# A change to a kernel

A Trainium2 kernel in Tile. Each change is traced through the code before it is run; then its result is given, and at the end why.

## The inputs

From the reference program:

~~~python
D_MODEL = 1024
BATCH = 1
SEQ = 1024
DEPTH = 2
N_MIXERS = 2
N_ATTN_LAYERS = (DEPTH + N_MIXERS - 1) // N_MIXERS
N_GMLP_LAYERS = DEPTH // N_MIXERS
HEAD_DIM = 64
N_HEADS = D_MODEL // HEAD_DIM
N_KV_HEADS = N_HEADS // 4
KV_GROUP = N_HEADS // N_KV_HEADS
Q_WIDTH = N_HEADS * HEAD_DIM
KV_WIDTH = N_KV_HEADS * HEAD_DIM
QKV_WIDTH = Q_WIDTH + 2 * KV_WIDTH
Q_BLOCK = 128
ROPE_THETA = 10000.0
ROPE_PAIRS_AXIS = HEAD_DIM // 4
GRID_W = 64
GMLP_FFN = 6 * D_MODEL
GMLP_HALF = GMLP_FFN // 2
GMLP_CHUNK = 128
GMLP_GROUPS = 16
GMLP_GROUP_WIDTH = GMLP_HALF // GMLP_GROUPS
MLP_HIDDEN = 4 * D_MODEL
N_MOD = 6
EPS = 1e-6
kernel_name = "hybrid_gqa_gmlp_adaln_encoder"
_drawn_inputs = setup_inputs
def setup_inputs(seed: int = 0) -> dict:
    key = jax.random.key(seed)
    ks = jax.random.split(key, 20)
    def nrm(k, shape, scale):
        return jax.random.normal(k, shape, jnp.float32) * scale
    return {
        "x": nrm(ks[0], (BATCH, SEQ, D_MODEL), 1.0),
        "c": nrm(ks[1], (BATCH, D_MODEL), 1.0),
        "ada_w": nrm(ks[2], (DEPTH, D_MODEL, N_MOD * D_MODEL), 0.5 * D_MODEL ** -0.5),
        "ada_b": nrm(ks[3], (DEPTH, N_MOD * D_MODEL), 0.01),
        "norm1_g": 1.0 + nrm(ks[4], (DEPTH, D_MODEL), 0.05),
        "norm2_g": 1.0 + nrm(ks[5], (DEPTH, D_MODEL), 0.05),
        "attn_w_qkv": nrm(ks[6], (N_ATTN_LAYERS, D_MODEL, QKV_WIDTH), D_MODEL ** -0.5),
        "attn_q_norm_g": 1.0 + nrm(ks[7], (N_ATTN_LAYERS, HEAD_DIM), 0.05),
        "attn_k_norm_g": 1.0 + nrm(ks[8], (N_ATTN_LAYERS, HEAD_DIM), 0.05),
        "attn_w_o": nrm(ks[9], (N_ATTN_LAYERS, Q_WIDTH, D_MODEL), Q_WIDTH ** -0.5),
        "gmlp_w_in": nrm(ks[10], (N_GMLP_LAYERS, D_MODEL, GMLP_FFN), D_MODEL ** -0.5),
        "gmlp_b_in": nrm(ks[11], (N_GMLP_LAYERS, GMLP_FFN), 0.01),
        "gmlp_ln_g": 1.0 + nrm(ks[12], (N_GMLP_LAYERS, GMLP_HALF), 0.05),
        "gmlp_ln_b": nrm(ks[13], (N_GMLP_LAYERS, GMLP_HALF), 0.01),
        "gmlp_w_s": nrm(ks[14], (N_GMLP_LAYERS, GMLP_GROUPS, GMLP_CHUNK, GMLP_CHUNK), GMLP_CHUNK ** -0.5),
        "gmlp_b_s": 1.0 + nrm(ks[15], (N_GMLP_LAYERS, GMLP_GROUPS, GMLP_CHUNK), 0.05),
        "gmlp_w_out": nrm(ks[16], (N_GMLP_LAYERS, GMLP_HALF, D_MODEL), GMLP_HALF ** -0.5),
        "mlp_w_in": nrm(ks[17], (DEPTH, D_MODEL, MLP_HIDDEN), D_MODEL ** -0.5),
        "mlp_w_out": nrm(ks[18], (DEPTH, MLP_HIDDEN, D_MODEL), MLP_HIDDEN ** -0.5),
    }
def setup_inputs(seed=0):
    import zlib
    import numpy as np
    out = dict(_drawn_inputs(seed))
    spreads = {}
    factors = {'norm1_g': 3.169,
     'attn_q_norm_g': 8.0,
     'attn_k_norm_g': 8.0,
     'gmlp_b_in': 8.0,
     'gmlp_ln_g': 5.684,
     'gmlp_ln_b': 48.039,
     'gmlp_b_s': 5.513}
    for name, (base, spread) in spreads.items():
        noise = np.random.default_rng([zlib.crc32(name.encode()), seed]).standard_normal(out[name].shape)
        drawn = base * np.exp(spread * noise) if base else spread * noise
        out[name] = __import__('jax').numpy.asarray(drawn.astype(out[name].dtype))
    for name, factor in factors.items():
        out[name] = (out[name] * factor).astype(out[name].dtype)
    return out
~~~

## The kernel

This version passes the check below. Parts that the changes do not touch are left out, as marked.

~~~python
import math
from contextlib import ExitStack
import numpy as np
import concourse.bass as bass
import concourse.tile as tile
from concourse import mybir
from concourse._compat import with_exitstack
from concourse.masks import make_identity
F32 = mybir.dt.float32
F32R = mybir.dt.float32r
AF = mybir.ActivationFunctionType
ALU = mybir.AluOpType
AX = mybir.AxisListType
PSUM = bass.MemoryType.PSUM
P = 128
D = 1024
KT = 8
# ... lines 18 to 23 left out
CB = 512
INS = (
    "xT", "cond", "ada", "ada_b", "ng", "wqkv", "qkg", "wo", "wu", "wv", "bu", "bv",
    "lng", "lnb", "ws", "bs", "wgo", "wi", "wm", "rope", "sel",
)
@with_exitstack
def encoder_kernel(ctx: ExitStack, tc: tile.TileContext, t: dict, out: bass.AP):
    nc = tc.nc
    V, S, G, T = nc.vector, nc.scalar, nc.gpsimd, nc.tensor
    const = ctx.enter_context(tc.tile_pool(name="const", bufs=1))
    small = ctx.enter_context(tc.tile_pool(name="small", bufs=3))
    mem = ctx.enter_context(tc.tile_pool(name="mem", bufs=1))
    uid = [0]
    def nm(s):
        uid[0] += 1
        return f"{s}_{uid[0]}"
    def pin(ins):
        tc.keep_in_program_order(ins)
    def slot(dt=F32, shape=(P, 512)):
        return mem.tile(list(shape), dt, tag="t", name=nm("t"), bufs=SLOTS["t"])
    def xslot(dt=F32):
        return mem.tile([P, 512], dt, tag="x", name=nm("x"), bufs=SLOTS["x"])
    part = {}
    def cut(n):
# ... lines 48 to 50 left out
        part.update(es=es, n=n, pool=es.enter_context(tc.tile_pool(name=nm("part"), bufs=1)))
    def cwide(dt=F32, shape=(1024,)):
        return part["pool"].tile([P] + list(shape), dt, tag="c", name=nm("c"), bufs=4)
    def cslot(dt=F32):
        return part["pool"].tile([P, 512], dt, tag="c", name=nm("c"), bufs=8)
    def wide(tag, dt=F32, shape=(1024,)):
        if tag == "c":
            return cwide(dt, shape)
        return mem.tile([P] + list(shape), dt, tag=tag, name=nm(tag), bufs=SLOTS[tag])
    def f32(ap):
        return ap.bitcast(F32)
    ident = const.tile([P, P], F32, name="ident")
    make_identity(nc, ident)
    identr = const.tile([P, P], F32R, name="identr")
    V.tensor_copy(identr, ident)
    ones = const.tile([P, P], F32, name="ones")
    V.memset(ones, 1.0)
    epst = const.tile([P, 1], F32, name="epst")
# ... lines 69 to 79 stand in the diff
        raw = wide("w", F32, shape)
        src = t[key[0]]
        for i in key[1:]:
            src = src[i]
        nc.sync.dma_start(raw, src)
        hi = wide("s", F32R, shape)
        lo = wide("s", F32R, shape)
        S.copy(hi, raw)
        G.tensor_tensor(lo, raw, f32(hi), ALU.subtract)
        issued.append((key, hi, lo))
    used = [0]
    def load_w(*key):
        i = used[0]
        used[0] += 1
        while len(issued) < min(i + 1 + AHEAD, len(plan)):
            issue_w()
        k, hi, lo = issued[i]
        issued[i] = None
        assert k == key, (k, key)
        return hi, lo
    mod = const.tile([P, 2, 6, KT], F32, name="mod")
    adab = const.tile([P, 2, 6, KT], F32, name="adab")
    ng = const.tile([P, 2, 2, KT], F32, name="ng")
    amod = const.tile([P, 2, 2, KT], F32, name="amod")
    cond = []
    def load_cond(tile_):
        cond[:] = [tile_]
        nc.sync.dma_start(tile_, t["cond"].broadcast_to([P, D]))
    def silu_cond():
        S.activation(cond[0], cond[0], AF.Silu)
    def mod_load(layer, j, k, tag="w", pool_eng=False, late=True):
        raw = wide(tag)
        ld = nc.sync.dma_start(raw, t["ada"][layer, j * KT + k])
        if tag == "w":
            pin(ld)
        acc = mod[:, layer, j, k : k + 1]
        if pool_eng:
            G.tensor_tensor(raw, raw, cond[0], ALU.mult)
            S.activation(raw, raw, AF.Identity, accum_out=acc)
            S.activation(acc, acc, AF.Identity, bias=adab[:, layer, j, k : k + 1])
        else:
            ins = V.scalar_tensor_tensor(raw, raw, 1.0, cond[0], ALU.mult, ALU.mult, accum_out=acc)
            if late:
                pin(ins)
            V.tensor_tensor(acc, acc, adab[:, layer, j, k : k + 1], ALU.add)
    def mod_scale(layer, which, k):
        V.scalar_tensor_tensor(amod[:, layer, which, k : k + 1], mod[:, layer, 3 * which + 1, k : k + 1],
                               1.0, ng[:, layer, which, k : k + 1], ALU.add, ALU.mult)
    pending = [(0, j, k) for j in (2, 4, 3, 5) for k in range(KT)]
    pending += [(1, j, k) for j in (1, 0, 2, 4, 3, 5) for k in range(KT)]
    def mods(n, pool_eng=False, tag="w"):
        for _ in range(min(n, len(pending))):
            layer, j, k = pending.pop(0)
            mod_load(layer, j, k, tag, pool_eng)
            if j in (1, 4):
                mod_scale(layer, j // 3, k)
# ... lines 136 to 147 left out
    class SquareSum:
        def __init__(self):
            self.acc = None
        def add(self, xk):
            sq = slot()
            S.activation(sq, xk, AF.Square)
            if self.acc is None:
                self.acc = sq
            else:
                V.tensor_tensor(self.acc, self.acc, sq, ALU.add)
    def norm_rstd(sqs, bank):
        return norm_rb(norm_ss(sqs, bank), bank)
    def norm_ss(sqs, bank):
        acc = sqs.acc
        ps = bank("ss")[:, :4]
# ... lines 163 to 172 left out
        ps = bank("rb")
        T.matmul(ps, ones, dg, start=True, stop=True)
# ... lines 175 to 181 left out
    def norm_hl(u, layer, which, k):
        sh = mod[:, layer, 3 * which, k : k + 1]
        hi = slot(F32R)
        S.activation(hi, u, AF.Identity, bias=sh)
        lo = slot(F32R)
        V.scalar_tensor_tensor(lo, u, sh, f32(hi), ALU.add, ALU.subtract)
        return hi, lo
    def norm_apply(xt, layer, which, rb):
        us, hs = [], []
# ... lines 191 to 196 left out
    def split(src, eng=None):
        hi, lo = slot(F32R), slot(F32R)
        S.copy(hi, src)
        (eng or V).tensor_tensor(lo, src, f32(hi), ALU.subtract)
        return hi, lo
    def norm_h(xk, layer, which, k, rb, eng):
        u = slot()
        eng.tensor_tensor(u, xk, rb, ALU.mult)
        S.activation(u, u, AF.Identity, scale=amod[:, layer, which, k : k + 1],
                     bias=mod[:, layer, 3 * which, k : k + 1])
# ... lines 207 to 220 left out
    def forms_b(f, xt, layer, which, rb, order):
        raw = f.pop("raw")
        src = {q: [None] * 4 for q in "345678"}
        src["4"] = [raw[kt + 4] for kt in range(4)]
        b12, b22, t3 = src["5"], src["3"], src["7"]
# ... lines 226 to 228 left out
        def forms(kt):
# ... lines 230 to 233 left out
            b11, b21 = raw.pop(kt), raw.pop(kt + 4)
# ... lines 235 to 240 left out
        def later(q):
# ... lines 242 to 245 left out
    def winograd(wsrc, npair, f, sink, first=0, hook=None):
# ... lines 247 to 262 left out
        early = len(units)
        for p in range(npair):
            units += [(q, p) for q in ("65473" if p < first else "1265473")]
        sf = {}
# ... lines 267 to 269 left out
        def prep(i):
            q, p = units[i]
            if i + TA < early:
                load_passing(*units[i + TA])
            if (q, p) in passing:
                sf[(q, p)] = split(passing.pop((q, p)))
                return
            w_ = wide("s", F32R)
            hi, lo = w_[:, :512], w_[:, 512:]
            sf[(q, p)] = hi, lo
            src = half(p, {"1": "11", "2": "12", "6": "11", "5": "21", "4": "22", "7": "22", "3": "12"}[q])
            if q == "6":
                a11, a12, a21, a22 = (half(p, c) for c in ("11", "12", "21", "22"))
                V.tensor_tensor(a21, a21, a22, ALU.add)
                V.tensor_tensor(a11, a21, a11, ALU.subtract)
                V.tensor_tensor(a12, a12, a11, ALU.subtract)
            elif q == "7":
                V.tensor_tensor(src, src, half(p, "11"), ALU.subtract)
            S.copy(hi, src)
            V.tensor_tensor(lo, src, f32(hi), ALU.subtract)
            if q == "3":
                for m in (2 * p, 2 * p + 1):
                    del raws[m]
                    load()
        c1, c3 = {}, {}
        def run(q, p):
            hi, lo = sf.pop((q, p))
            ps = (bank_y if q in "257" else bank_x)("w" + q)
            for kt in range(4):
                th, tl = f[(q, kt)]
                a = slice(kt * P, (kt + 1) * P)
                T.matmul(ps, hi[:, a], th, start=kt == 0, stop=False)
                T.matmul(ps, hi[:, a], tl, start=False, stop=False)
                T.matmul(ps, lo[:, a], th, start=False, stop=kt == 3)
            if q == "1":
                c1[p] = cslot()
                S.copy(c1[p], ps)
            elif q == "2":
                c = cslot()
                V.tensor_tensor(c, ps, c1[p], ALU.add)
                sink(c, 2 * p, 0)
            elif q == "6":
                V.tensor_tensor(c1[p], ps, c1[p], ALU.add)
            elif q == "5":
                c3[p] = cslot()
                V.tensor_tensor(c3[p], ps, c1[p], ALU.add)
            elif q == "4":
                V.tensor_tensor(c1[p], ps, c1[p], ALU.add)
            elif q == "7":
                c = c1.pop(p)
                V.tensor_tensor(c, ps, c, ALU.add)
                sink(c, 2 * p + 1, 0)
                c = cslot()
                V.tensor_tensor(c, ps, c3[p], ALU.add)
                sink(c, 2 * p + 1, 1)
            elif q == "3":
                c = c3.pop(p)
                V.tensor_tensor(c, ps, c, ALU.add)
                sink(c, 2 * p, 1)
        for _ in range(4):
# ... lines 330 to 347 left out
    p_x = ctx.enter_context(tc.tile_pool(name="p_x", bufs=4, space=PSUM))
    def bank_x(s, shape=(P, 512), dt=F32):
        return p_x.tile(list(shape), dt, tag="mm", name=nm(s))
    def bank_y(s, shape=(P, 512), dt=F32):
        return p_y.tile(list(shape), dt, tag="mm", name=nm(s))
# ... lines 353 to 361 left out
    if True:
        wq = {}
        def qkv_w(cb, kp, eng, keep=False):
            raw = wide("c", F32, (2, CB))
            nc.sync.dma_start(raw, t["wqkv"][cb, kp])
            for i in range(2):
                if not keep:
                    hi, lo = slot(F32R), slot(F32R)
                else:
                    hl = wide("s" if kp < 2 else "w", F32R)
                    hi, lo = hl[:, :CB], hl[:, CB:]
# ... lines 373 to 375 left out
        def qkv_mm(cb, kp, ps, hp):
            for i in range(2):
                k = 2 * kp + i
                wh, wl = wq[(cb, k)]
# ... lines 380 to 393 left out
        def k_copies(ps):
            raws = []
            for jj in range(2):
                raw = slot()
# ... lines 398 to 401 left out
        def q_copies(ps):
            raws = []
            for j in range(4):
                raw = slot()
# ... lines 406 to 408 left out
        def values(hf, ps):
            for j in range(4):
                v_ = slot(F32R)
# ... lines 412 to 425 left out
        def qk_rope(src, i, tt, nt=1):
# ... lines 427 to 429 left out
            dst, t2 = slot(), slot()
# ... lines 431 to 486 left out
        def first_h(kp):
            us = []
# ... lines 489 to 519 left out
        for cb, kp in ((0, 0), (0, 1), (1, 0), (0, 2), (1, 1), (0, 3), (1, 2), (1, 3)):
# ... lines 521 to 532 left out
        ps = banks(True)
# ... lines 534 to 583 left out
        ps = banks(False)
# ... lines 585 to 595 left out
    def load_sel():
        for i in range(2):
            raw, s_ = slot(F32, (32, 512)), slot(F32R, (32, 512))
# ... lines 599 to 612 left out
    def wo_prep(hf, dt):
# ... lines 614 to 617 left out
        hi, lo = slot(F32R), slot(F32R)
# ... lines 619 to 621 left out
    def wo_mm(m, halves, bank):
        wh, wl = load_w("wo", m)
        ps = {hf: bank("wo") for hf in halves}
        for hf in halves:
            for k in range(KT):
                hi, lo = on[(k, hf)]
# ... lines 628 to 630 left out
        for hf in halves:
# ... lines 632 to 634 left out
    with ExitStack() as es:
# ... lines 636 to 683 left out
        def h_stage(u, sp):
            pt, hi = u.t[sp]
            lo = slot(F32R)
            pin(V.tensor_tensor(lo, pt, f32(hi), ALU.subtract))
            u.pt.append((hi, lo))
        def v_stage(u, sp):
            if sp == 0:
                u.po = bank_x("o", (P, 256))
            hi, lo = u.pt[sp]
# ... lines 693 to 704 left out
            dst = ot[(dt, hf)][a : a + 64, (u.qq % 2) * 256 : (u.qq % 2) * 256 + 256]
            pin(S.copy(dst, u.po[b : b + 64]))
            u.fin = (dst, u.po[a : a + 64])
        def f_stage(u, _):
            dst, src = u.fin
# ... lines 710 to 731 left out
        mods(QM[11], False, "c")
# ... lines 733 to 736 left out
        deferred.append(lambda: rr2.append(q_sums(r2)))
        for j in range(4):
            deferred.append(lambda j=j: q_rope(1, 2, r2, rr2[0], (j,)))
        del hs, hs1, xs, xs1, rb, rb1, ps, pk, pq, rk, kk, kd, sq0, sq1, wq, r1
        for i in range(nu + 2):
# ... lines 742 to 748 left out
            for op in ORDER.split():
                f, w, j = op[0], int(op[1]), int(op[2])
                if f == "m":
                    if deferred and i >= DEF:
                        deferred.pop(0)()
                    elif WO_AT <= i < WO_AT + 10:
                        if i == WO_AT:
                            load_sel()
                        elif i == WO_AT + 1:
# ... lines 758 to 760 left out
                    elif MODS and (i % MODS == 1 or i >= nu):
                        mods(1, MODP)
                elif f == "q":
# ... lines 764 to 767 left out
                else:
                    u = (u0, u1, u2)[w]
                    if u and (i or f not in "se"):
                        stages[f](u, j)
            if i == nu - 1:
                x[0] = [load_x(0, k) for k in range(KT)]
            if i == nu:
                wo_mm(0, (0,), bank_x)
# ... lines 776 to 820 stand in the diff
            more(f, RW, None)
            if i == HB:
                rest.append(norm_ss(sqB, bank_y))
            elif i == HB + 1:
# ... lines 825 to 858 stand in the diff
            x[1] = [load_x(1, k) for k in range(KT)]
        for dt in PREP[m - 1]:
            wo_prep(1, dt)
        wo_mm(m, (0,), bank_y)
        mods(WOM[m])
    for m in range(4, KT):
        wo_mm(m, (0, 1), bank_y)
        mods(WOM[m])
    for m in range(4):
        wo_mm(m, (1,), bank_y)
        if m == 0:
            fA = norm_ss(sqA, bank_x)
        elif m == 1:
            fA = forms_a(x[0], 0, 1, norm_rb(fA, bank_x))
# ... lines 873 to 876 left out
    lng = const.tile([P, 24], F32, name="lng")
    lnb = const.tile([P, 24], F32, name="lnb")
    nc.sync.dma_start(bu, t["bu"])
    nc.sync.dma_start(lng, t["lng"])
    nc.sync.dma_start(lnb, t["lnb"])
    sq = {0: SquareSum(), 1: SquareSum()}
    fg = []
    def add_sq(hf, m):
        sq[hf].add(x[hf][m])
    def norm_hook(layer, which, bank):
        dg = []
        def hook(m):
            if m == HK:
                dg.append(norm_ss(sq[0], bank))
                sq[0] = SquareSum()
            elif m == HK + 2:
                fg.append(forms_a(x[0], layer, which, norm_rb(dg[0], bank)))
                more(fg[-1], RA, None)
            elif m > HK + 2:
                more(fg[-1], RO, None)
        return hook
    mlp(0, fA, sqB, add_sq, norm_hook(1, 0, bank_y))
    pieces = {}
    for ct in range(24):
        i, r = divmod(ct, 3)
        if r == 0:
            pieces[ct] = ((2 * i, 0, P),)
        elif r == 1:
            pieces[ct] = ((2 * i, 0, 64), (2 * i + 1, 64, 64))
# ... lines 906 to 913 stand in the diff
            nc.sync.dma_start(xd[hf][k], x[hf][k])
    def wino_v(f, hook):
        raws = {}
        def load(p, i, half):
            odd = p % 2
            for kp in (2 * half, 2 * half + 1):
                tag = "wc"[i ^ (odd and i != half)]
                raws[(p, i, kp)] = wide(tag)
                nc.sync.dma_start(raws[(p, i, kp)].rearrange("p (i c) -> p i c", i=2), t["wv"][2 * p + i, kp])
        def half(p, q, kt):
            i, h = int(q[0]) - 1, int(q[1]) - 1
            return raws[(p, i, 2 * h + kt // 2)][:, (kt % 2) * CB : (kt % 2 + 1) * CB]
        sf = {}
        def prep(p, q, kt):
            w_ = wide("s", F32R)
            hi, lo = w_[:, :512], w_[:, 512:]
            sf[(p, q, kt)] = hi, lo
            a11, a12, a21, a22 = (half(p, c, kt) for c in ("11", "12", "21", "22"))
            src = {"1": a11, "2": a12, "7": a11, "5": a21, "4": a22, "3": a12}.get(q)
            if q == "6":
                src = xslot()
                G.tensor_tensor(a11, a11, a21, ALU.subtract)
                (V if p else G).tensor_tensor(src, a22, a11, ALU.subtract)
                G.tensor_tensor(a12, a12, src, ALU.subtract)
            elif q == "5":
                G.tensor_tensor(a21, a21, a22, ALU.add)
            S.copy(hi, src)
            V.tensor_tensor(lo, src, f32(hi), ALU.subtract)
            if kt == 3 and p < 2 and q in "7543":
# ... lines 943 to 949 stand in the diff
        def done(p, q, ps):
            if q == "1":
                cur["b"] = [xslot(), xslot()]
                for i in range(2):
                    cb = 2 * p + i
                    nc.sync.dma_start(cur["b"][i], t["bv"][:, cb * CB : (cb + 1) * CB].broadcast_to([P, CB]))
                G.tensor_tensor(cur["b"][1], cur["b"][1], cur["b"][0], ALU.subtract)
                cur["l"] = [xslot() for _ in range(4)]
            elif q == "6":
                cur["u"] = [xslot() for _ in range(4)]
            l, u = cur["l"], cur.get("u")
            for j in range(4):
                if q == "1":
                    V.tensor_tensor(l[j], ps[j], cur["b"][0], ALU.add)
                elif q == "2":
                    c = xslot()
                    V.tensor_tensor(c, ps[j], l[j], ALU.add)
                    sink(c, 2 * p, j)
                elif q == "6":
                    V.tensor_tensor(l[j], ps[j], l[j], ALU.add)
                    G.tensor_tensor(u[j], l[j], cur["b"][1], ALU.add)
                elif q == "7":
                    V.tensor_tensor(u[j], ps[j], u[j], ALU.add)
                elif q == "5":
                    c = xslot()
                    V.tensor_tensor(c, ps[j], u[j], ALU.add)
                    V.tensor_tensor(l[j], ps[j], l[j], ALU.add)
                    sink(c, 2 * p + 1, 4 + j)
                elif q == "4":
                    V.tensor_tensor(u[j], ps[j], u[j], ALU.add)
                    sink(u[j], 2 * p + 1, j)
                elif q == "3":
                    V.tensor_tensor(l[j], ps[j], l[j], ALU.add)
                    sink(l[j], 2 * p, 4 + j)
# ... lines 984 to 986 left out
        for u_ in units[:LAV]:
            prep(*u_)
        for i, (p, q, kt) in enumerate(units):
            if i + LAV < len(units):
                prep(*units[i + LAV])
            if kt == 0:
                bank = (bank_x, bank_y)[(i // 4) % 2]
                ps = [bank("v") for _ in range(4)]
            hi, lo = sf.pop((p, q, kt))
            if i in (0, 4):
                more(f, 0, 4 - i)
            th, tl = f[(q, kt)]
            for j in range(4):
                a = slice(j * P, (j + 1) * P)
                T.matmul(ps[j], th[:, a], hi, start=kt == 0, stop=False)
                T.matmul(ps[j], th[:, a], lo, start=False, stop=False)
                T.matmul(ps[j], tl[:, a], hi, start=False, stop=kt == 3)
            if kt == 3:
                done(p, q, ps)
            if hook:
                hook(i)
            for _ in range(min(len(stats), 2 if i > SD else 0)):
# ... lines 1009 to 1037 stand in the diff
            more(f, RW, None)
            if i == HBV:
                spill(0)
                rest.append(norm_ss(sqB, bank_y))
            elif i == HBV + 1:
                rest[:] = forms_b(f, x[1], 1, 0, norm_rb(rest[0], bank_y), "7543")
            elif i > HBV and rest and (i <= HBV + 5 or i % 2):
                rest.pop(0)()
                if len(rest) == 4:
                    spill(1)
        cut(4)
        wino_v(f, at)
        cut(8)
        mv = small.tile([P, 8, 2], F32, tag="mv", name=nm("mv"), bufs=1)
        for j in range(8):
            V.bn_aggr(mv[:, j], st[:, j].rearrange("p a b -> p (a b)"))
        ms = small.tile([P, 8], F32, tag="ms", name=nm("ms"))
        V.tensor_scalar(ms, mv[:, :, 1], EPS, None, ALU.add)
# ... lines 1056 to 1132 stand in the diff
    def store(hf, m):
        nc.sync.dma_start(out[m * P : (m + 1) * P, hf * HALF : (hf + 1) * HALF], x[hf][m])
    mlp(1, fg[1], sq[1], store, None)
    part["es"].close()
SLOTS = {"t": 58, "x": 16, "w": 4, "s": 5}
AHEAD = 1
LA = 3
LAV = 3
HA = 3
# ... lines 1142 to 1147 stand in the diff
HBV = 2
WO_AT = 54
MODS = 16
DEF = 0
RA = 2
RO = 1
RQ = 3
RW = 2
# ... lines 1156 to 1165 left out
def _pack(inp):
    a = {k: np.ascontiguousarray(v) for k, v in inp.items()}
    t = {}
    t["xT"] = a["x"][0].T
    t["cond"] = a["c"]
    t["ada"] = a["ada_w"].transpose(0, 2, 1).reshape(2, 48, P, D)
    t["ada_b"] = a["ada_b"].reshape(2, 6, KT, P).transpose(0, 3, 1, 2)
    t["ng"] = np.stack([a["norm1_g"], a["norm2_g"]], 1).reshape(2, 2, KT, P).transpose(0, 3, 1, 2)
    perm = np.concatenate([np.arange(0, HD, 2), np.arange(1, HD, 2)])
    hp = (np.arange(20)[:, None] * HD + perm[None]).reshape(-1)
# ... lines 1176 to 1178 left out
    t["wqkv"] = w.reshape(4, 2, P, 3, CB).transpose(3, 0, 2, 1, 4)
    sw = np.concatenate([perm[32:], perm[:32]])
    gq, gk = a["attn_q_norm_g"][0], a["attn_k_norm_g"][0]
    t["qkg"] = np.stack([np.stack([gq[perm], gq[sw]]), np.stack([gk[perm], gk[sw]])])
    t["wo"] = a["attn_w_o"][0].reshape(KT, P, KT, P).transpose(2, 1, 0, 3)
    gw = a["gmlp_w_in"][0]
    t["wu"] = gw[:, :3072].reshape(KT, P, 24, P).transpose(2, 1, 0, 3)
    t["wv"] = gw[:, 3072:].reshape(4, 2, P, 6, CB).transpose(3, 0, 2, 1, 4)
    t["bu"] = a["gmlp_b_in"][0, :3072].reshape(24, P).T
    t["bv"] = a["gmlp_b_in"][:, 3072:]
    t["lng"] = a["gmlp_ln_g"][0].reshape(24, P).T
# ... lines 1190 to 1198 stand in the diff
    inv = (10000.0 ** (-np.arange(16, dtype=np.float32) / np.float32(16))).astype(np.float32)
    ang = np.concatenate([row[:, None] * inv, col[:, None] * inv], -1).astype(np.float64)
    cos, sin = np.cos(ang), np.sin(ang)
    rope = np.stack([np.concatenate([cos, cos], -1), np.concatenate([-sin, sin], -1)]).astype(np.float32)
    t["rope"] = rope.reshape(2, 8, P, HD).transpose(0, 2, 1, 3).reshape(2, P, 512)
    sel = np.zeros((32, KT, P), np.float32)
    for dt in range(KT):
        for m in range(P):
            sel[2 * dt + m // 64, dt, m] = 1.0
            sel[16 + 2 * dt + m // 64, dt, m] = 1.0
    t["sel"] = sel.reshape(32, KT * P)
    return {k: np.ascontiguousarray(t[k]) for k in INS}
def kernel(**inputs):
# ... lines 1212 to 1224 left out
    return np.ascontiguousarray(np.asarray(got).T)[None]
~~~

## The check

Each version is built for the chip and then run in the instruction-level simulator with its race detector on. The run must end, and the outputs must be finite and agree with the reference within bounds. A version can fail by a data race, a semaphore race, a deadlock, NaN or inf, wrong values, a read of memory that it has not written, or a refusal by the build. The simulator fills memory that was never written with NaN and refuses most reads of bytes that still belong to an earlier tile. Tile gives a tile its slot at its first write; tiles of one tag take their slots in the order in which the code first writes them, while other ready work may be reordered; a deadlock over slots is found when the kernel is built.

## Change 1, to the kernel above

~~~diff
--- before.py
+++ after.py
@@ -69,11 +69,6 @@
     V.memset(epst, EPS)
     kw = (KT, P)
     plan = [(("wo", m), kw) for m in (*range(KT), *range(4))]
-    def plan_mlp(l):
-        return [(("wm", l, b, mp), (2, 4, P)) for b in (*range(8), 7) for mp in range(4)]
-    plan += plan_mlp(0)
-    plan += [(("wgo", b, mp), (2, 4, P)) for b in (*range(6), 5) for mp in range(4)]
-    plan += plan_mlp(1)
     issued = []
     def issue_w():
         key, shape = plan[len(issued)]
@@ -776,45 +771,165 @@
         del qn, kst, vt
     es_a.close()
     p_y = ctx.enter_context(tc.tile_pool(name="p_y", bufs=4, space=PSUM))
-    def out_block(wsrc, g, hid, b, halves, done=None, hook=None):
-        for mp in range(4):
-            wh, wl = load_w(*wsrc, b, mp)
+    class Out:
+        def __init__(self, wsrc, forms, nblk, gate):
+            self.wsrc, self.forms, self.nblk, self.gate = wsrc, forms, nblk, gate
+            self.n = 28 * nblk
+            self.w, self.raw, self.f, self.sf, self.acc = {}, {}, {}, {}, {}
+            todo = []
+            def at(i, fn, *args):
+                todo.append((max(i, -OUT_PRE), len(todo), fn, args))
+            for b in range(nblk):
+                for p in range(4):
+                    at(28 * b - 8 + p, self.load_w, b, "11", p)
+                    at(28 * b - 4 + p, self.load_w, b, "22", p)
+                for s in range(2):
+                    at(28 * b - 5 + 2 * s, self.load_w2, b, "12", s)
+                    at(28 * b - 2 + 2 * s, self.load_w2, b, "21", s)
+            for i in range(self.n):
+                at(i - FS - FA, self.load_f, i)
+            for i in range(self.n):
+                at(i - FS, self.split_f, i)
+                at(i - LO, self.prep, i)
+            self.todo = sorted(todo, key=lambda e: e[:2])
+        def where(self, i):
+            g, r = divmod(i, 4)
+            b, q = divmod(g, 7)
+            return b, "1264753"[q], r
+        def ahead(self, i):
+            while self.todo and self.todo[0][0] <= i:
+                _, _, fn, args = self.todo.pop(0)
+                fn(*args)
+        def load_w(self, b, c, p):
+            a = slot()
+            nc.sync.dma_start(a, self.wsrc[b, int(c[0]) - 1, int(c[1]) - 1, p // 2][:, p % 2])
+            self.w[(c, p)] = a
+        def load_w2(self, b, c, s):
+            a = wide("w", F32, (2, 512))
+            nc.sync.dma_start(a, self.wsrc[b, int(c[0]) - 1, int(c[1]) - 1, s])
             for i in range(2):
-                m = 2 * mp + i
-                ps = {hf: bank_y("out") for hf in halves}
+                self.w[(c, 2 * s + i)] = a[:, i]
+        def load_f(self, i):
+            b, q, kt = self.where(i)
+            self.raw[i] = slot()
+            nc.sync.dma_start(self.raw[i], self.forms[4 * b + kt][q])
+        def split_f(self, i):
+            self.f[i] = split(self.raw.pop(i))
+        def prep(self, i):
+            _, q, p = self.where(i)
+            a11, a12, a21, a22 = (self.w[(c, p)] for c in ("11", "12", "21", "22")) if q != "1" else \
+                (self.w[("11", p)], None, None, None)
+            if q == "2":
+                G.tensor_tensor(a21, a21, a22, ALU.add)
+            elif q == "6":
+                G.tensor_tensor(a11, a21, a11, ALU.subtract)
+            elif q == "4":
+                G.tensor_tensor(a12, a12, a11, ALU.subtract)
+            elif q == "7":
+                G.tensor_tensor(a22, a22, a11, ALU.subtract)
+            src = {"1": a11, "2": a12, "6": a11, "4": a22, "7": a22, "5": a21, "3": a12}[q]
+            w_ = wide("s", F32R)
+            hi, lo = w_[:, :512], w_[:, 512:]
+            self.sf[i] = hi, lo
+            S.copy(hi, src)
+            (G if q in OG else V).tensor_tensor(lo, src, f32(hi), ALU.subtract)
+        def run(self, hook=None, done=None):
+            later = {}
+            for i in range(self.n):
+                self.ahead(i)
+                b, q, p = self.where(i)
+                hi, lo = self.sf.pop(i)
+                ps = (bank_x, bank_y)[i % 2]("out")
                 for kt in range(4):
-                    for hf in halves:
-                        hi, lo = hid[(4 * b + kt, hf)]
-                        T.matmul(ps[hf], wh[:, i, kt], hi, start=kt == 0, stop=False)
-                        T.matmul(ps[hf], wh[:, i, kt], lo, start=False, stop=False)
-                    for hf in halves:
-                        hi, lo = hid[(4 * b + kt, hf)]
-                        T.matmul(ps[hf], wl[:, i, kt], hi, start=False, stop=kt == 3)
-                for hf in halves:
-                    V.scalar_tensor_tensor(x[hf][m], ps[hf], g[:, m : m + 1], x[hf][m], ALU.mult, ALU.add)
-                    if done:
-                        done(hf, m)
+                    th, tl = self.f[i - p + kt]
+                    a = slice(kt * P, (kt + 1) * P)
+                    T.matmul(ps, hi[:, a], th, start=kt == 0, stop=False)
+                    T.matmul(ps, hi[:, a], tl, start=False, stop=False)
+                    T.matmul(ps, lo[:, a], th, start=False, stop=kt == 3)
+                for fn in later.pop(i, ()):
+                    fn()
+                self.take(i, b, q, p, ps, done, later)
                 if hook:
-                    hook(m)
+                    hook(i)
+        def take(self, i, b, q, p, ps, done, later):
+            acc = self.acc
+            def add(hf, j, v):
+                m = 2 * p + j
+                V.scalar_tensor_tensor(x[hf][m], v, self.gate[:, m : m + 1], x[hf][m], ALU.mult, ALU.add)
+            if b < self.nblk - 1:
+                if q in "243":
+                    add(*{"2": (0, 0), "4": (0, 1), "3": (1, 0)}[q], ps)
+                elif b == 0:
+                    acc[(q, p)] = slot()
+                    S.copy(acc[(q, p)], ps)
+                else:
+                    V.tensor_tensor(acc[(q, p)], ps, acc[(q, p)], ALU.add)
+                return
+            a1, a6, a5, a7 = (acc[(c, p)] for c in "1657")
+            if q == "1":
+                G.tensor_tensor(a6, a6, a1, ALU.add)
+                add(0, 0, a1)
+                add(0, 0, ps)
+                V.tensor_tensor(a6, ps, a6, ALU.add)
+            elif q == "2":
+                add(0, 0, ps)
+                done(0, 2 * p)
+            elif q == "6":
+                V.tensor_tensor(a6, ps, a6, ALU.add)
+                G.tensor_tensor(a7, a7, a6, ALU.add)
+            elif q == "4":
+                add(0, 1, ps)
+            elif q == "7":
+                V.tensor_tensor(a7, ps, a7, ALU.add)
+                add(0, 1, a7)
+                done(0, 2 * p + 1)
+                G.tensor_tensor(a6, a6, a5, ALU.add)
+                G.tensor_tensor(a7, a7, a5, ALU.add)
+                later[i + OL] = [lambda: add(1, 0, a6), lambda: add(1, 1, a7)]
+            elif q == "5":
+                add(1, 0, ps)
+                add(1, 1, ps)
+                done(1, 2 * p + 1)
+            else:
+                add(1, 0, ps)
+                done(1, 2 * p)
+    OUT_FORMS = "1234567"
     dram = ctx.enter_context(tc.tile_pool(name="dram", bufs=1, space=bass.MemoryType.DRAM))
+    def spread(tiles, dst, spare):
+        b11, b12, b21, b22 = (tiles[a] for a in ((0, 0), (0, 1), (1, 0), (1, 1)))
+        t3 = spare()
+        G.tensor_tensor(t3, b22, b12, ALU.subtract)
+        G.tensor_tensor(b12, b12, b11, ALU.subtract)
+        G.tensor_tensor(b11, b22, b12, ALU.subtract)
+        G.tensor_tensor(b21, b21, b11, ALU.subtract)
+        return [lambda: nc.sync.dma_start(dst["7"], t3), lambda: nc.sync.dma_start(dst["5"], b12),
+                lambda: nc.sync.dma_start(dst["6"], b11), lambda: nc.sync.dma_start(dst["4"], b21)]
+    def early(q):
+        return {(0, 0): "1", (1, 0): "2", (1, 1): "3"}.get(q)
+    def forms_dram(n):
+        return [{q: dram.tile([P, 512], F32, name=nm("hf")) for q in OUT_FORMS} for _ in range(n)]
     def mlp(layer, f, sqB, done, hook):
-        hidden = [[dram.tile([P, 512], F32, name=nm("hid")) for _ in range(2)] for _ in range(32)]
+        hidden = forms_dram(16)
+        out_ = Out(t["wm"][layer], hidden, 4, mod[:, layer, 5])
         cut(8)
+        quad = {}
+        stores = []
         def sink(c, m, hf):
             S.activation(c, c, AF.Relu)
             S.activation(c, c, AF.Square)
-            nc.scalar.dma_start(hidden[m][hf], c)
-        hid = {}
-        def load_hid(kt):
-            if kt < 32:
-                for hf in range(2):
-                    raw = slot()
-                    nc.sync.dma_start(raw, hidden[kt][hf])
-                    hid[(kt, hf)] = raw
-        def split_hid(kt):
-            if kt < 32:
-                for hf in range(2):
-                    hid[(kt, hf)] = split(hid[(kt, hf)])
+            p = m // 2
+            quad[(m, hf)] = c
+            q = early((m % 2, hf))
+            if q:
+                nc.scalar.dma_start(hidden[p][q], c)
+                if q == "1" and p < FIRST:
+                    del quad[(m, hf)]
+                elif q == "2" and p < FIRST:
+                    quad[(m - 1, 0)] = cslot()
+                    nc.sync.dma_start(quad[(m - 1, 0)], hidden[p]["1"])
+            else:
+                tiles = {(j, h): quad.pop((m + j, h)) for j in range(2) for h in range(2)}
+                stores.extend(spread(tiles, hidden[p], cslot))
         n = 16 * 7
         rest = []
         def at(i):
@@ -825,34 +940,22 @@
                 rest[:] = forms_b(f, x[1], layer, 1, norm_rb(rest[0], bank_y), "5473")
             elif i > HB and rest:
                 rest.pop(0)()
-            if i == n - 6:
-                for kt in range(4):
-                    load_hid(kt)
-            elif i in (n - 5, n - 4):
-                for kt in range(2):
-                    split_hid(kt + 2 * (i - n + 5))
-            elif i == n - 3:
-                issue_w()
-                for kt in range(4, 4 + HA):
-                    load_hid(kt)
+            if stores and i % 7 > 0 and i % 7 != 6:
+                stores.pop(0)()
+            out_.ahead(i - n)
         winograd(lambda m: t["wi"][layer, m], 16, f, sink, FIRST, at)
+        while stores:
+            stores.pop(0)()
         if pending:
             cut(4)
             load_cond(cwide())
             silu_cond()
-        for b in range(7):
-            def inner(m):
-                if m % 2:
-                    split_hid(4 * b + 4 + m // 2)
-                    load_hid(4 * b + 4 + HA + m // 2)
-                if b:
-                    mods(1)
-            out_block(("wm", layer), mod[:, layer, 5], hid, b, (0, 1), None, inner)
-            for kt in range(4 * b, 4 * b + 4):
-                for hf in range(2):
-                    del hid[(kt, hf)]
-        out_block(("wm", layer), mod[:, layer, 5], hid, 7, (0,), done)
-        out_block(("wm", layer), mod[:, layer, 5], hid, 7, (1,), done, hook)
+        def at_out(i):
+            if pending and i >= MO[0] and (i - MO[0]) % MO[1] < MO[2]:
+                mods(1, False, "c")
+            if hook and i >= out_.n - 8:
+                hook(i - out_.n + 8)
+        out_.run(at_out, done)
     wo_sums(1)
     for m in range(1, 4):
         if m == 1:
@@ -906,8 +1009,7 @@
         else:
             pieces[ct] = ((2 * i + 1, 0, P),)
     xd = [[dram.tile([P, 512], F32, name=nm("xd")) for _ in range(KT)] for _ in range(2)]
-    ud = [[dram.tile([P, 512], F32, name=nm("ud")) for _ in range(2)] for _ in range(24)]
-    vd = [[dram.tile([P, 512], F32, name=nm("vd")) for _ in range(8)] for _ in range(6)]
+    vd = [[dram.tile([2, P, 2, 256], F32, name=nm("vd")) for _ in range(4)] for _ in range(6)]
     st = small.tile([P, 8, 6, 6], F32, tag="st", name="st", bufs=1)
     def spill(hf):
         for k in range(KT):
@@ -943,7 +1045,8 @@
                 load(p + 1, *{"7": (0, 0), "5": (0, 1), "4": (1, 1), "3": (1, 0)}[q])
         def sink(c, cb, tt):
             S.activation(c, c, AF.Gelu)
-            nc.scalar.dma_start(vd[cb][tt], c)
+            nc.scalar.dma_start(vd[cb][tt // 2][:, :, tt % 2].rearrange("e p c -> p e c"),
+                                c.rearrange("p (e c) -> p e c", e=2))
             stats.append(lambda: V.bn_stats(st[:, tt, cb], c))
         cur = {}
         stats = []
@@ -1009,29 +1112,24 @@
                 stats.pop(0)()
         while stats:
             stats.pop(0)()
-    ws = []
-    bt = []
-    bb = []
-    def consts_load():
-        i = len(ws)
+    ws = {}
+    bb = {}
+    bt = {}
+    def consts_load(i):
         for a, src in ((ws, t["ws"][:, i * 512 : (i + 1) * 512]),
                        (bb, t["bs"][:, i * 512 : (i + 1) * 512].broadcast_to([P, 512]))):
-            a.append(slot())
-            nc.sync.dma_start(a[-1], src)
-    def consts():
-        i = len(ws) - 1
-        while len(bt) < (6 * i + 9) // 4:
-            bt.append(slot())
+            a[i] = xslot()
+            nc.sync.dma_start(a[i], src)
+    def consts(i):
         ps = bank_y("rs")
         T.matmul(ps, ones, ws[i], start=True, stop=True)
-        for ct in range(24):
+        tiles = [xslot(), xslot()]
+        for ct in range(6 * i, 6 * i + 6):
+            bt[ct] = tiles[(ct % 6) // 4][:, (ct % 6 % 4) * P : (ct % 6 % 4 + 1) * P]
             for g, a, n in pieces[ct]:
-                if g // 4 == i:
-                    V.scalar_tensor_tensor(
-                        bt[ct // 4][a : a + n, (ct % 4) * P : (ct % 4 + 1) * P],
-                        ps[a : a + n, (g % 4) * P : (g % 4 + 1) * P], lnb[a : a + n, ct : ct + 1],
-                        bb[i][a : a + n, (g % 4) * P : (g % 4 + 1) * P], ALU.mult, ALU.add)
-        bb[i] = None
+                V.scalar_tensor_tensor(
+                    bt[ct][a : a + n], ps[a : a + n, (g % 4) * P : (g % 4 + 1) * P], lnb[a : a + n, ct : ct + 1],
+                    bb[i][a : a + n, (g % 4) * P : (g % 4 + 1) * P], ALU.mult, ALU.add)
     def gmlp(f, sqB, done, hook):
         rest = []
         def at(i):
@@ -1056,77 +1154,83 @@
         r = rsqrt_small(ms, 8)
         nmr = small.tile([P, 8], F32, tag="nmr", name=nm("nmr"))
         V.scalar_tensor_tensor(nmr, mv[:, :, 0], -1.0, r, ALU.mult, ALU.mult)
+        uv = forms_dram(12)
+        out_ = Out(t["wgo"], uv, 3, mod[:, 1, 2])
+        us, vs, mixed, stores = {}, {}, {}, []
         def sink(c, m, hf):
             S.activation(c, c, AF.Gelu, bias=bu[:, m : m + 1])
-            nc.scalar.dma_start(ud[m][hf], c)
-        vs, us, uv = {}, {}, {}
-        def load_u(b):
-            for ct in range(4 * b, 4 * b + 4):
-                for hf in range(2):
-                    us[(ct, hf)] = cslot()
-                    nc.sync.dma_start(us[(ct, hf)], ud[ct][hf])
-        def load_v(b):
+            us[(m, hf)] = c
+        def load_v(p):
+            vs[p] = []
+            for jj in range(4):
+                v_ = xslot().rearrange("p (j c) -> p j c", j=2)
+                nc.sync.dma_start(v_, vd[p // 2][jj][p % 2])
+                vs[p].append(v_)
+        def norm_v(p, j):
+            v_ = vs[p][j // 2][:, j % 2]
+            S.activation(v_, v_, AF.Identity, scale=r[:, j : j + 1], bias=nmr[:, j : j + 1])
+        def mix(ct, hf):
+            ps = bank_x("mix")
+            c0 = (ct % 2) * P
+            for j in range(4):
+                for g, a, n in pieces[ct]:
+                    T.matmul(ps[a : a + n, j * P : (j + 1) * P],
+                             vs[ct // 2][2 * hf + j // 2][:, j % 2, c0 + a : c0 + a + n],
+                             ws[g // 4][:, (g % 4) * P : (g % 4 + 1) * P], start=True, stop=True)
+            w_ = cslot()
+            V.scalar_tensor_tensor(
+                w_.rearrange("p (n q) -> p n q", n=4), ps.rearrange("p (n q) -> p n q", n=4),
+                lng[:, ct : ct + 1], bt[ct].unsqueeze(1).broadcast_to([P, 4, P]), ALU.mult, ALU.add)
+            mixed[(ct, hf)] = w_
+        def times(p, j, hf):
+            w_ = mixed[(2 * p + j, hf)]
+            (G if (j, hf) in TG else V).tensor_tensor(w_, w_, us.pop((2 * p + j, hf)), ALU.mult)
+            q = early((j, hf))
+            if q:
+                stores.append(lambda: nc.sync.dma_start(uv[p][q], w_))
+        def spread_uv(p):
+            tiles = {(j, hf): mixed.pop((2 * p + j, hf)) for j in range(2) for hf in range(2)}
+            stores.extend(spread(tiles, uv[p], xslot))
+        order = ((0, 0), (1, 0), (1, 1), (0, 1))
+        steps = []
+        def at(i, fn, *args):
+            steps.append((i, len(steps), fn, args))
+        for p in range(12):
+            i = 7 * p
+            at(i - 4 if p else -1, load_v, p)
             for j in range(8):
-                v_ = slot()
-                nc.sync.dma_start(v_, vd[b][j])
-                S.activation(v_, v_, AF.Identity, scale=r[:, j : j + 1], bias=nmr[:, j : j + 1])
-                vs[(b, j)] = v_
+                at(i - 1 + (j // 4) if p else -1, norm_v, p, j)
+            if p % 3 == 0:
+                at(i - 5 if p else -1, consts_load, p // 3)
+                at(i if p else 3, consts, p // 3)
+            for k, (j, hf) in enumerate(order):
+                at(i + 2 + k + (0 if p else 2), mix, 2 * p + j, hf)
+                at(i + ((3, 6, 6, 7)[k] if p else (6, 6, 7, 8)[k]), times, p, j, hf)
+            at(i + (8 if p else 9), spread_uv, p)
+        steps.sort(key=lambda e: e[:2])
+        def upto(i):
+            while steps and steps[0][0] <= i:
+                _, _, fn, args = steps.pop(0)
+                fn(*args)
         n = 12 * 7
         def at_u(i):
-            if i == 0:
-                for hf in range(2):
-                    for k in range(KT):
-                        x[hf][k] = xslot()
-                        nc.sync.dma_start(x[hf][k], xd[hf][k])
-            elif i == n - 6:
-                load_v(0)
-            elif i == n - 5:
-                consts_load()
-            elif i == n - 3:
-                load_u(0)
-                issue_w()
-                consts()
-            elif i == n - 2:
-                mix(0)
-            elif i == n - 1:
-                mix(1)
-        def mix(ct):
-            b, c0 = ct // 4, (ct % 4) * P
-            for hf in range(2):
-                ps = bank_x("mix")
-                for j in range(4):
-                    for g, a, n in pieces[ct]:
-                        T.matmul(ps[a : a + n, j * P : (j + 1) * P], vs[(b, 4 * hf + j)][:, c0 + a : c0 + a + n],
-                                 ws[g // 4][:, (g % 4) * P : (g % 4 + 1) * P], start=True, stop=True)
-                w_ = slot()
-                V.scalar_tensor_tensor(
-                    w_.rearrange("p (n q) -> p n q", n=4), ps.rearrange("p (n q) -> p n q", n=4),
-                    lng[:, ct : ct + 1],
-                    bt[b][:, c0 : c0 + P].unsqueeze(1).broadcast_to([P, 4, P]), ALU.mult, ALU.add)
-                V.tensor_tensor(w_, w_, us[(ct, hf)], ALU.mult)
-                uv[(ct, hf)] = split(w_)
+            upto(i)
+            if stores:
+                stores.pop(0)()
+            out_.ahead(i - n)
+        upto(-1)
         winograd(lambda m: t["wu"][m], 12, f, sink, 0, at_u)
-        mix(2)
-        mix(3)
-        load_v(1)
-        load_u(1)
-        for b in range(5):
-            def inner(m):
-                if (b, m) in ((0, 0), (1, 2), (3, 0)):
-                    consts_load()
-                elif (b, m) in ((0, 2), (1, 6), (3, 2)):
-                    consts()
-                if m % 2:
-                    mix(4 * b + 4 + m // 2)
-                if m == 7 and b < 4:
-                    load_v(b + 2)
-                    load_u(b + 2)
-            out_block(("wgo",), mod[:, 1, 2], uv, b, (0, 1), None, inner)
-            for ct in range(4 * b, 4 * b + 4):
-                for hf in range(2):
-                    del uv[(ct, hf)]
-        out_block(("wgo",), mod[:, 1, 2], uv, 5, (0,), done)
-        out_block(("wgo",), mod[:, 1, 2], uv, 5, (1,), done, hook)
+        upto(n + 9)
+        while stores:
+            stores.pop(0)()
+        for hf in range(2):
+            for k in (0, 2, 4, 6, 1, 3, 5, 7):
+                x[hf][k] = xslot()
+                nc.sync.dma_start(x[hf][k], xd[hf][k])
+        def at_out(i):
+            if i >= out_.n - 8:
+                hook(i - out_.n + 8)
+        out_.run(at_out, done)
     sqB = sq[1]
     sq[1] = SquareSum()
     gmlp(fg[0], sqB, add_sq, norm_hook(1, 1, bank_y))
@@ -1142,6 +1246,14 @@
 SD = 9
 TA = 3
 FIRST = 6
+OUT_PRE = 6
+FS = 5
+FA = 3
+LO = 3
+OL = 2
+OG = ""
+TG = ((0, 0), (1, 0), (1, 1), (0, 1))
+MO = (8, 2, 1)
 RB = 6
 HK = 0
 HB = 2
@@ -1190,9 +1302,11 @@
     t["lnb"] = a["gmlp_ln_b"][0].reshape(24, P).T
     t["ws"] = a["gmlp_w_s"][0].transpose(2, 0, 1).reshape(P, 2048)
     t["bs"] = a["gmlp_b_s"].reshape(1, 2048)
-    t["wgo"] = a["gmlp_w_out"][0].reshape(6, 4, P, 4, 2, P).transpose(0, 3, 2, 4, 1, 5)
+    t["wgo"] = a["gmlp_w_out"][0].reshape(3, 4, 2, P, 2, 2, 2, P).transpose(0, 6, 2, 4, 3, 5, 1, 7).reshape(
+        3, 2, 2, 2, P, 2, CB)
     t["wi"] = a["mlp_w_in"].reshape(2, KT, P, 32, P).transpose(0, 3, 2, 1, 4)
-    t["wm"] = a["mlp_w_out"].reshape(2, 8, 4, P, 4, 2, P).transpose(0, 1, 4, 3, 5, 2, 6)
+    t["wm"] = a["mlp_w_out"].reshape(2, 4, 4, 2, P, 2, 2, 2, P).transpose(0, 1, 7, 3, 5, 4, 6, 2, 8).reshape(
+        2, 4, 2, 2, 2, P, 2, CB)
     pos = np.arange(SEQ)
     row = (pos // 64 - 8).astype(np.float32)
     col = (pos % 64 - 32).astype(np.float32)
~~~

### Trace

1. The hunks in order.
- Hunk 1: `plan` keeps only the 12 `wo` entries, so tags "w" and "s" lose the `wm`/`wgo` prefetch.
- Hunk 2: `out_block` becomes class `Out` (tags "t", "w", "s"; banks of `bank_x` and `bank_y`). `spread`, `early` and `forms_dram` are new. The `sink` of `mlp` now keeps tiles of tag "c" in `quad`.
- Hunk 3: the hook of `mlp` pops `stores` and calls `out_.ahead(i - n)`; `at_out` issues `mods(1, False, "c")`.
- Hunks 4 and 5: `ud` goes, and `vd` gets shape [2, P, 2, 256].
- Hunk 6: `consts_load` and `consts` move to `xslot`, tag "x".
- Hunk 7: `gmlp` is rescheduled through `steps`, with `uv` in DRAM forms.
- Hunks 8 and 9: new constants, and host layouts of `wgo` and `wm`.

2. Hunk 1. Could `load_w` still ask for a missing entry? `wo_mm` runs m = 0..7 and then 0..3, which is 12 calls. The prefetch is capped by `min(i + 1 + AHEAD, len(plan))`. The removed `issue_w()` calls belonged to the removed consumers. Closed by the `min`.

3. Algebra of `Out`. `spread` gives "5" = b12-b11, "6" = b22-b12+b11, "7" = b22-b12 and "4" = b21-"6". `prep` forms a21+a22 at "2", S2 = a21+a22-a11 at "6", a12-S2 at "4" and a22-S2 = a11-a21 at "7". The sums needed are C11 = P1+P2, C21 = P1+P6+P7+P4, C12 = P1+P6+P5+P3 and C22 = P1+P6+P7+P5. `take` adds "2" to (0,0), "4" to (0,1) and "3" to (1,0), where the arguments are (hf, j). The last block adds a1+ps to (0,0), a7 to (0,1), and a6+a5 and a7+a5 to hf 1. All four agree.

4. Timing of `later` and the hook. In the last block "7" with p = 0 sits at relative index 16, so its `later` entry runs at 18, before "5" at 20. All `done(0, m)` calls end at 19, and `hook(0)` runs at 20 = 28-8. `sq[0]` is complete by then.

5. Weight tiles of `Out`. Does a reload overtake a use? "11" reloads at 20+p; its last read is the `prep` of "7" at 13+p. "22" reloads at 24+p; its last read is also at 13+p. "12" with s = 0 reloads at 23, after the preps of "3" for p = 0, 1 at 21 and 22. s = 1 reloads at 25, after the prep at 24. "21" reloads at 26 and 28, after the last "5" prep at 20. Tag "w" holds at most four. Tag "s" holds indices i..i+3, four of 5. Closed.

6. Tag "t" in `Out.run`: 8 weight tiles, at most nine split forms (18), 3 raws and 16 accumulators make 45 of 58. A split or a square sum adds a few. Room remains.

7. `mods` in `at_out`: i = 8, 10, ..., 110 gives up to 52 calls while `pending` lasts, where the old loop made 6*8 = 48. `cut(4)` is followed by `load_cond(cwide())`, so one of four wide slots is held and three serve `mod_load`. Closed.

8. Tag "c" in the winograd of `mlp`, ordinary pair p >= 6, units "1265473". `c1` makes 1; "2" makes Q00 (2); "5" makes `c3` (3). "7" turns `c1` into Q10 and writes Q11 (4). "3" turns `c3` into Q01, and `spread` takes `t3` (5). The four stores drain over the next pair, which adds `c1` and Q00 meanwhile. The peak is about 6 of the 8 in `tag="c", name=nm("c"), bufs=8`. This closes for p >= 6 only.

9. The same for p < FIRST = 6. `units += [(q, p) for q in ("65473" if p < first else "1265473")]` leaves "1" and "2" out for these pairs. They must therefore stand in the part before `early = len(units)`, since "6" reads `c1[p]`. The lines that build that part are left out, but no order inside it changes that all six "1" units precede the first "6". When ("6", 0) starts, `c1[0]`..`c1[5]` are six live "c" tiles, each still read by its own "6".

10. Is the early phase itself within 8? "2" takes one more tile. For q == "1" and p < FIRST the tile is stored to `hidden[p]["1"]` and then dropped by `del quad[(m, hf)]`, so 6+1 = 7. It fits.

11. Pair p = 0 by hand.
- Start: `c1[0..5]`, 6 live.
- "6": in place, 6.
- "5": `c3[0] = cslot()`, 7.
- "4": in place, 7.
- "7", first half: `c = c1.pop(p)` becomes Q10 in the same tile, 7. `sink(c, 1, 0)` gives `early` = "2", stores the tile and keeps it in `quad[(1, 0)]`. Then `quad[(m - 1, 0)] = cslot()` with its `dma_start` writes an eighth tile.
- "7", second half: `c = cslot()` and `V.tensor_tensor(c, ps, c3[p], ALU.add)` is the first write of a ninth tile.

12. Can any of the eight be free by then? `c1[1]`..`c1[5]` are read by "6" of pairs 1..5. `c3[0]` is read by this very add and again at "3". Q10 is b21 of `spread`, read and rewritten by `G.tensor_tensor(b21, b21, b11, ALU.subtract)` and then stored as "4". Q00 is b11 of the same `spread`. The previous code let Q10 go after its DRAM store, so its peak was 5 + `c3` + Q10 + new = 8, exactly the pool.

13. Could reordering help? Q10, Q00 and `c3[0]` are released only after `spread` of pair 0, which reads Q11, the tile waiting for a slot. `c1[1]` becomes Q10 of pair 1 and lives until `spread` of pair 1. That spread needs `c3[1]` and the reload of pair 1, and both are first written after Q11 in the order of the tag. The others follow in the same way. No slot can be released ahead of the ninth write, so the wait is circular. Even past that point, `t3` at "3" would again be a ninth beside `c1[1..5]`, Q00, Q10, Q11 and Q01.

14. Remaining places. `vd[cb][tt // 2][:, :, tt % 2]` is written as [e, p, c] viewed p e c, and read as `vd[p // 2][jj][p % 2]`, [P, 2, 256]: consistent. `consts(i)` covers ct 6i..6i+5, whose pieces use g = 4i..4i+3: consistent. GpSimd operands in `spread`, `prep` and `times` are SBUF tiles; the Trainium skill allows GpSimd no PSUM access, and none is made.

15. Weighing. The arithmetic and layouts hold. The fault is nine simultaneously live tiles in the eight-slot tag "c" at unit ("7", 0) of the first `mlp`. It is the same on every schedule and is met when slots are assigned. The forecast is a deadlock over slots, found at the build.

Verdict before the run: it deadlocks (chance of passing: 5 in 100).

### Result

The version deadlocked.

~~~text
DeadlockException: Deadlock detected!
Tile x_3231_13618 (needed by I-13620, InstDMACopy from kernel.py::1058) is waiting for a slot of tag 'x' of pool 'mem' (bufs=16); all of that tag's slots are held by x_1732_6723, x_1733_6725, x_1734_6727, x_1735_6729, x_1736_6731, x_1737_6733, x_1738_6735, x_1739_6737, x_1768_6879, x_1769_6881, x_1770_6883, x_1771_6885, x_1772_6887, x_1773_6889, x_1774_6891, x_1775_6893.
Tile c_2156_8221 (needed by I-8222, InstTensorTensor from kernel.py::318) is waiting for a slot of tag 'c' of pool 'part_2019' (bufs=8); all of that tag's slots are held by c_2035_7750, c_2039_7769, c_2044_7790, c_2055_7832, c_2061_7856, c_2074_7899, c_2150_8177, c_2155_8219.
Tile t_2435_10233 (needed by I-10234, InstDMACopy from kernel.py::805) is waiting for a slot of tag 't' of pool 'mem' (bufs=58); all of that tag's slots are held by t_1878_7471, t_1879_7472, t_1881_7478, t_1882_7479, t_1889_7520, t_1890_7521, t_1892_7527, t_1893_7528, t_1895_7534, t_1896_7535, t_1900_7570, t_1901_7571, t_1903_7577, t_1904_7578, t_1905_7581, t_1906_7582, t_2068_7874, t_2069_7875, t_2079_7911, t_2080_7912, t_2089_7949, t_2090_7950, t_2097_7981, t_2098_7982, t_2103_8009, t_2104_8010, t_2105_8013, t_2106_8014, t_2107_8017, t_2108_8018, t_2109_8021, t_2110_8022, t_2114_8049, t_2115 [cut]
Tile w_2195_8502 (needed by I-8503, InstDMACopy from kernel.py::251) is waiting for a slot of tag 'w' of pool 'mem' (bufs=4); all of that tag's slots are held by w_2163_8273, w_2164_8275, w_2179_8387, w_2180_8389.
Tile w7_2186_8431 (needed by I-8432, InstMatmult from kernel.py::296) is waiting for a slot of tag 'mm' of pool 'p_y' (bufs=4); all of that tag's slots are held by w5_2165_8277, w5_2181_8391, w7_2154_8202, w7_2170_8317.
Tile w3_2190_8459 (needed by I-8460, InstMatmult from kernel.py::296) is waiting for a slot of tag 'mm' of pool 'p_x' (bufs=4); all of that tag's slots are held by w3_2158_8229, w3_2174_8344, w4_2168_8299, w4_2184_8413.
[cut]
~~~

## Trying a fix

Steps 11 to 13 found this. `c_2156_8221` is the Q11 tile of pair 0; of its eight holders, six match `c1[0]` to `c1[5]`, and `c_2150_8177` and `c_2155_8219` match `c3[0]` and reloaded Q00. Step 13 undercounts `t3`: it would be tenth. The peak is `FIRST` + 4.

~~~diff
--- before.py
+++ after.py
@@ -1246,5 +1246,5 @@
 SD = 9
 TA = 3
-FIRST = 6
+FIRST = 4
 OUT_PRE = 6
 FS = 5
~~~

With four early pairs the peak at `t3` of pair 0 is c1[1..3], Q00, Q10, Q11, Q01 and `t3`, eight of 8, and `spread` can then release its five. The risk is order: "6" now starts at unit 8, likely just after the four `forms` steps at 4 to 7, with "5", "4", "7" and "3" each one unit behind. Left-out lines may rest on six pairs, and later phases may hide another fault, though their counts seem to fit. Chance of passing: 68 in 100.

The patched version gave wrong values.

~~~text
output 0 (1, 1024, 1024): relative error 1.690e-01 (under 2e-2 is asked for); farthest at (0, 52, 785): 27.447769165039062 for 2.7255513668060303
~~~

### A second try, on top of the first

The first try's cause held: the slot deadlock is gone, and a second fault it hid now shows. `times` only queues `nc.sync.dma_start(uv[p][q], w_)`, and `at_u` pops one entry per unit. From unit 13 on, each pair leaves forms "2" and "3" queued after its unit 6. Pair 11 does so at i = 83, the last hook. Then `upto(n + 9)` runs `spread_uv(11)`, step 85, with no pop between. Its `G.tensor_tensor(b21, b21, b11, ALU.subtract)` overwrites that tile, so `uv[11]["2"]` receives form "4". In `take`, "2" reaches only (0, 0), token half 0 and even feature blocks; token 52, feature 785 (m = 6) fits. Change 1 brought this tail. The queue must drain before that `spread_uv`; earlier pairs pop "2" before theirs, and `mlp` stores its early forms at once.

~~~diff
--- before.py
+++ after.py
@@ -1221,4 +1221,7 @@
         upto(-1)
         winograd(lambda m: t["wu"][m], 12, f, sink, 0, at_u)
+        upto(n)
+        while stores:
+            stores.pop(0)()
         upto(n + 9)
         while stores:
~~~

Step 84 still runs `times` for (0, 1); the drain then issues stores "2" and "3" of pair 11 before step 85 changes b21, and Tile makes the subtraction wait for the store. The four stores of `spread` follow in the old loop. No tile or slot is added, so no new deadlock is expected. The reported element matches the damaged product. What remains is a third fault of value in other forms, whose recounts agreed. Chance of passing: 91 in 100.

The patched version passed the check.

The passing run confirms both repairs together; it was not run on a chip. The first run tested `FIRST = 4` alone and showed the deadlock gone. The drain cures the second fault: it issues store "2" before its tile changes. Draining in `spread_uv` before its call of `spread` should also serve. Given up are the early "1" and "2" units of pairs 4 and 5. That the `forms` steps fit four pairs was a guess at left-out lines.

## Why change 1 failed

A tag's live tiles may not exceed its `bufs` when their release depends on the tile that waits. The rule comes from the code and the first message. Before the change, each quadrant's tile was free after its own DRAM store, so the peak was eight. Keeping the quadrants for `spread` took that away. Five early pairs would not do: "7" takes 8, but "3" takes 4 + 4 + 1 = 9.

The second fault has its own rule, from the code and the second run: a queued store reads its tile as it stands when the store is issued in program order, so it has to be issued before the tile is rewritten in place. Tile then makes the rewrite wait for the store. Before the change, the `sink` of `gmlp` stored each tile to `ud` at once, and the product stayed on chip.

On a chip. The build stops while the instructions are being ordered, so no program exists and nothing reaches a chip.

The trace in hindsight. The forecast was right, and by the real cause. Steps 9 to 12 decided it, by counting six `c1`, `c3[0]`, the reload and then Q11. Step 9 rested on left-out lines for the early part of `units`, and the held tiles bear it out.

Step 13 is false where it says "`t3` at "3" would again be a ninth". Beside `c1[1..5]` (5) and Q00, Q10, Q11 and Q01 (4), `t3` is the tenth.

Step 15 is also false where it says "The arithmetic and layouts hold". Steps 3 and 14 checked the formulas and the shapes, but not when the queued stores of `times` are issued against the in-place work of `spread`. The deadlock hid that fault until the first try removed it. The patched version drains `stores` after `upto(n)`, before the last `spread_uv`.

To carry over. When a sink begins to keep or reload tiles that it used to store and drop, recount the live tiles of that tag at each unit of the first pair, including the tiles prepared ahead for later pairs (`FIRST`) and the scratch tile at the end, against `bufs`. When it queues its stores, check for every pair, and for the last one where the hooks run out, that each is issued before its tile is rewritten.
